# A change to a kernel

A Trainium2 kernel in Tile. Each change is traced through the code before it is run; then its result is given, and at the end why.

## The inputs

From the reference program:

~~~python
D_MODEL = 1024
BATCH = 1
SEQ = 512
DEPTH = 1
GRID_W = 64
CTX_LEN = 256
RWKV_HEADS = 8
RWKV_HEAD_DIM = 64
RWKV_WIDTH = RWKV_HEADS * RWKV_HEAD_DIM
DECAY_LORA = 64
ICLR_LORA = 64
GATE_LORA = 128
SGU_WIDTH = 512
SGU_GROUPS = 8
CHUNK = 128
N_EXPERTS = 32
TOP_K = 4
D_EXPERT = D_MODEL
SWIGLU_LIMIT = 7.0
SWIGLU_ALPHA = 1.702
ROW_BLOCK = 128
N_BRANCHES = 2
RMS_EPS = 1e-6
LN_EPS = 1e-5
GN_EPS = 64e-5
RWKV_SPLIT = (RWKV_WIDTH, RWKV_WIDTH, RWKV_WIDTH, DECAY_LORA, DECAY_LORA, ICLR_LORA, ICLR_LORA, GATE_LORA)
RWKV_COLS = 3 * RWKV_WIDTH + 2 * DECAY_LORA + 2 * ICLR_LORA + GATE_LORA
SGU_COLS = 2 * SGU_WIDTH
GATE_COLS = N_BRANCHES * D_MODEL
IN_COLS = RWKV_COLS + SGU_COLS + GATE_COLS
kernel_name = 'hybrid_rwkv7_chunksgu_moe_dit_layer'
_first_inputs = setup_inputs
_narrow_inputs = setup_inputs
~~~

The reference program's inputs, by name, type and shape:

~~~text
x: float32 [1, 512, 1024]
c: float32 [1, 1024]
ctx: float32 [1, 256, 1024]
c_ctx: float32 [1024]
w_ada: float32 [1, 1024, 6144]
b_ada: float32 [1, 6144]
norm1_g: float32 [1, 1024]
w_in: float32 [1, 1024, 4992]
shift_mu: float32 [1, 1920]
decay_w0: float32 [1, 2, 512]
decay_lora_b: float32 [1, 2, 64, 512]
iclr_a0: float32 [1, 2, 512]
iclr_lora_b: float32 [1, 2, 64, 512]
gate_lora_b: float32 [1, 128, 512]
k_k: float32 [1, 512]
k_a: float32 [1, 512]
r_k: float32 [1, 8, 64]
gn_w: float32 [1, 512]
gn_b: float32 [1, 512]
w_out_rwkv: float32 [1, 512, 1024]
sgu_ln_w: float32 [1, 512]
sgu_ln_b: float32 [1, 512]
sgu_w_spatial: float32 [1, 8, 128, 128]
sgu_b_spatial: float32 [1, 8, 128]
w_out_sgu: float32 [1, 512, 1024]
w_o: float32 [1, 1024, 1024]
norm2_g: float32 [1, 1024]
router_w: float32 [1, 1024, 32]
router_b: float32 [1, 32]
exp_w_gate: float32 [1, 32, 1024, 1024]
exp_b_gate: float32 [1, 32, 1024]
exp_w_up: float32 [1, 32, 1024, 1024]
exp_b_up: float32 [1, 32, 1024]
exp_w_down: float32 [1, 32, 1024, 1024]
exp_b_down: float32 [1, 32, 1024]
final_norm_g: float32 [1024]
~~~

## The kernel

This version passes the check below. Parts that the changes do not touch are left out, as marked.

~~~python
import math
from contextlib import ExitStack
import concourse.bass as bass
import concourse.tile as tile
from concourse import mybir
F32 = mybir.dt.float32
F32R = mybir.dt.float32r
BF = mybir.dt.bfloat16
I32 = mybir.dt.int32
U32 = mybir.dt.uint32
AF = mybir.ActivationFunctionType
OP = mybir.AluOpType
PSUM = bass.MemoryType.PSUM
DRAM = bass.MemoryType.DRAM
D = 1024
NCTX = 256
NLAT = 512
NT = NCTX + NLAT
NE = 32
ES = math.exp(-0.5)
FILLA = [2, 1, 1] * 16
UNIT = 6
NS0 = 8
TPOOL = 2
RAW = 6
NHOLD = 4
NHOLD2 = 4
XB = 3
NMM = 4
WLB = 3
PEV0, PEV1 = 99, 4
NW = [1, 2, 2, 0, 2, 0, 1, 2, 3, 2, 2, 2, 2]
PRE, PRE1 = (5, 9, 12), (12, 13, 14)
S_END, S_AB, S_SUB, NSUB, S_BON = 14, 14, 17, 4, 16
C_TRI = 0
C_MSK = C_TRI + 260
C_MSKC = C_MSK + 256
C_BLK = C_MSKC + 64
C_HS = C_BLK + 128
C_M01 = C_HS + 160
C_TRIS = C_M01 + 2
NEARLY = C_TRIS + 128
C_IOTA = 0
C_TOK = C_IOTA + 128
C_EB = C_TOK + 12
C_IOTA1 = C_EB + 32
NLATE = C_IOTA1 + 128
V_C = 0
V_N1 = V_C + 16
V_MU = V_N1 + 8
V_KK = V_MU + 15
V_KA = V_KK + 4
V_RK = V_KA + 4
V_GNW = V_RK + 4
V_GNB = V_GNW + 4
V_A0 = V_GNB + 4
NVEC = V_A0 + 8
def make_consts():
    import numpy as np
    c = np.zeros((128, NEARLY + NLATE), np.float32)
    p = np.arange(128)
    first = np.zeros((128, 148), np.float32)
    first[:, :128] = np.eye(128)
    same = (p[:, None] // 64 == p[None, :] // 64)
    for d in range(2):
        for b in range(2):
            for j in range(65):
                m = p % 64 < j if d == 0 else p % 64 >= j
                c[:, C_TRI + 130 * d + 65 * b + j] = np.where(p // 64 == b, 0.5 * (m - 0.5), 0.0)
# ... lines 70 to 76 stand in the diff
    c[:, C_BLK:C_BLK + 128] = same
    for pr in range(4):
        for h in range(2):
            c[64 * h:64 * h + 64, C_HS + 40 * pr + 2 * pr + h] = c[64 * h:64 * h + 64, C_HS + 40 * pr + 32 + 2 * pr + h] = 1.0
    for j in range(2):
        first[p % 32 == j, 128 + j] = 1.0
    for n in range(12):
        first[n, 130 + n] = first[32 + n, 130 + n] = 0.25
    c[:, C_M01] = (p // 32) % 2 == 0
    c[:, C_M01 + 1] = (p // 32) % 2 == 1
    for j in range(4):
        first[:, 142 + j] = p % 4 == j
    for j in range(2):
        first[:, 146 + j] = p % 2 == j
    l = c[:, NEARLY:]
    l[:, C_IOTA:C_IOTA + 128] = np.arange(128)
    l[:, C_IOTA1:C_IOTA1 + 128] = 1 + np.arange(128)
    c[:, C_TRIS:C_TRIS + 128] = p[:, None] < p[None, :]
    for i in range(4):
        l[:, C_TOK + 3 * i] = 128 * i
        l[:, C_TOK + 3 * i + 1] = p
        l[:, C_TOK + 3 * i + 2] = 1.0
    l[:, C_EB:C_EB + 32] = 1024.0 * np.arange(32)
    hst = np.zeros((40, 512), np.float32)
    for pr in range(4):
        for h in range(2):
            for j in range(0, 64, 32):
                hst[j + 2 * pr + h, 128 * pr + 64 * h:128 * pr + 64 * h + 64] = 1.0
    return c, hst, first
def layout(inp):
    import numpy as np
    g = {k: np.asarray(v) for k, v in inp.items()}
    a = {}
    c, hst, first = make_consts()
    a["first"] = first
    a["consts"] = c
    a["hst"] = hst
    pk = lambda v: np.ascontiguousarray(v.reshape(128, 8))
    ch = lambda v: np.ascontiguousarray(v.reshape(-1, 128).T)
    mu = g["shift_mu"][0]
    l0 = 1536
    mul = np.concatenate([mu[l0:l0 + 64], mu[l0 + 128:l0 + 192], mu[l0 + 64:l0 + 128], mu[l0 + 192:l0 + 256], mu[l0 + 256:], mu[512:1024], mu[1024:1536], mu[:512]])
    a["vec"] = np.concatenate([pk(g["c"][0]), pk(g["c_ctx"]), ch(g["norm1_g"][0]), ch(mul), ch(g["k_k"][0]), ch(g["k_a"][0]),
                               ch(g["r_k"][0].reshape(512)), ch(g["gn_w"][0]), ch(g["gn_b"][0]), ch(g["iclr_a0"][0].reshape(1024))], axis=1)
    assert a["vec"].shape == (128, NVEC)
    a["x"] = g["x"][0]
    a["ctx"] = g["ctx"][0]
    a["sgu_wT"] = np.ascontiguousarray(g["sgu_w_spatial"][0].transpose(2, 0, 1))
    for k in ("w_ada", "b_ada", "w_in", "decay_w0", "decay_lora_b", "iclr_lora_b", "gate_lora_b", "w_out_rwkv", "sgu_ln_w", "sgu_ln_b",
              "sgu_b_spatial", "w_out_sgu", "w_o", "norm2_g", "router_w", "router_b", "exp_w_gate", "exp_b_gate", "exp_w_up", "exp_b_up",
              "exp_w_down", "exp_b_down"):
        a[k] = g[k][0]
    a["final_norm_g"] = g["final_norm_g"]
    a["w_la"] = a["w_in"][:, l0:l0 + 256].reshape(1024, 2, 2, 64).transpose(0, 2, 1, 3).reshape(1024, 256)
    b = a["b_ada"].reshape(12, 512)
    a["b_ada"] = np.concatenate([b, np.zeros((20, 512), b.dtype), b])
    return {k: np.ascontiguousarray(v) for k, v in a.items()}
def bcast_rows(ap1d, n=128):
    return bass.AP(tensor=ap1d.tensor, offset=ap1d.offset, ap=[[0, n]] + [list(x) for x in ap1d.ap])
class K:
    def __init__(self, tc, A, out):
        self.tc, self.nc, self.A, self.out = tc, tc.nc, A, out
        self.rn = 2048
    def mm3(self, ps, aH, aL, bH, bL, first, last):
        mm = self.nc.tensor.matmul
        mm(ps, aH, bH, start=first, stop=False)
        mm(ps, aL, bH, start=False, stop=False)
        return mm(ps, aH, bL, start=False, stop=last)
    def load(self, ap, shape, tag="raw", eng=None):
        n = shape[0] * shape[1]
        t = self.ring.tile([128, self.rn], F32, name=tag)
        v = t[:, :n].rearrange("p (a b) -> p a b", a=shape[0])
        (eng or self.nc.sync).dma_start(v, ap)
        return v
    def split(self, raw, shape, pool_share=0.0):
        nc = self.nc
# ... lines 153 to 177 left out
    def ada_mm(self, n, ps):
        nc = self.nc
        nc.tensor.matmul(ps, self.sel4[:, n:n + 1].to_broadcast([44, 128]), self.bada, start=True, stop=False)
        for c in range(2):
            for h in range(2):
                raw = self.rB.tile([128, 1024], F32, name="raw").rearrange("p (a b) -> p a b", a=4)
                cs = slice(256 * c, 256 * c + 256)
# ... lines 185 to 203 left out
        one = keep.tile([128, 1], F32, name="one")
# ... lines 205 to 213 left out
    def row_stats(self, x, pool, rs, n=1024):
# ... lines 215 to 219 left out
        nc.scalar.activation(sd, ss, AF.Sqrt, bias=self.eps[:, 0:1], scale=1.0 / n)
# ... lines 221 to 233 left out
    def shift_lat(self, F, ps, m):
        nc = self.nc
        mu = lambda j: self.mu[:, j, m:m + 1]
        nc.scalar.activation(F, ps, AF.Copy, scale=mu(0))
        Fg = F.rearrange("p (r c) -> p r c", c=64)
        Pg = ps.rearrange("p (r c) -> p r c", c=64)
        st = nc.vector.scalar_tensor_tensor
        st(Fg[:, :, 1:], Pg[:, :, :63], mu(1), Fg[:, :, 1:], op0=OP.mult, op1=OP.add)
        st(Fg[:, :, :63], Pg[:, :, 1:], mu(2), Fg[:, :, :63], op0=OP.mult, op1=OP.add)
        st(F[:, 64:], ps[:, :448], mu(3), F[:, 64:], op0=OP.mult, op1=OP.add)
        st(F[:, :448], ps[:, 64:], mu(4), F[:, :448], op0=OP.mult, op1=OP.add)
    def shift_ctx(self, F, ps, m):
        nc = self.nc
        mu = lambda j: self.mu[:, j, m:m + 1]
        nc.scalar.activation(F, ps, AF.Copy, scale=mu(0))
        st = nc.vector.scalar_tensor_tensor
        st(F[:, 1:], ps[:, :255], mu(5), F[:, 1:], op0=OP.mult, op1=OP.add)
        st(F[:, :255], ps[:, 1:], mu(6), F[:, :255], op0=OP.mult, op1=OP.add)
# ... lines 252 to 265 left out
    def ada_row(self, j, tmp):
        nc = self.nc
        row = tmp.tile([1, 1024], F32, name="mrow", bufs=1)
        for h in range(2):
            hs = slice(512 * h, 512 * h + 512)
# ... lines 271 to 285 left out
    def start(self, pool, tmp, hcp):
# ... lines 287 to 293 left out
        mm = lambda *a, **kw: pe(nc.tensor.matmul, *a, **kw)
# ... lines 295 to 315 left out
        wa.append(aload(2, 1))
# ... lines 317 to 322 left out
        wa.append(aload(1, 0))
# ... lines 324 to 331 left out
        def ada_part(n, h, t, ps):
            if h == 0:
                mm(ps, self.sel4[:, n:n + 1].to_broadcast([44, 128]), self.bada, start=True, stop=False)
            for q in range(4):
                mm(ps[32 * q:32 * q + 32, :], self.sp[:, 4 * h + q, :], t[:, q, :], start=False, stop=(h == 1))
        def column(ms):
            ps = self.ps.tile([128, 16], F32, name="ada", bufs=1)
            for k in range(8):
                mm(ps[:, 2 * k:2 * k + 2], ms[k // 4][:, 128 * (k % 4):128 * (k % 4) + 128], self.sel2, start=True, stop=True)
# ... lines 341 to 370 left out
        for k in range(8):
            last = nc.scalar.activation(hH[:, k, :], xT[:, k, :], AF.Copy, scale=g1[:, k, 0:1])
# ... lines 373 to 393 left out
        wa.append(aload(1, 1))
        cx = wa_tile().rearrange("p a (b c) -> p (a b) c", b=2)
        def ctx_in(k):
# ... lines 397 to 400 left out
            for j in range(2):
                nc.scalar.activation(cx[:, k + j, :], ps[:, 256 * j:256 * j + 256], AF.Copy, scale=g1[:, k + j, 1:2])
# ... lines 403 to 431 left out
        for k in range(8):
            q = 32 * (k // 2)
            mm(pb[q:q + 32, 0:128], shp[:, k, :], gdr[:, k, :], start=(k % 2 == 0), stop=(k % 2 == 1))
        for k in range(8):
            q = 32 * (k // 2)
            mm(pb[q:q + 32, 128:384], shp[:, k, :], lar[:, k, :], start=(k % 2 == 0), stop=(k % 2 == 1))
# ... lines 438 to 443 left out
        for k in range(8):
            for d in range(2):
                ds = slice(128 * d, 128 * d + 128)
                pe(self.mm3, pcs[d][:, :256], H[:, k, ds], L[:, k, ds], self.cH[:, k, :], self.cL[:, k, :], k == 0, k == 7)
        for t in range(3):
            ts_ = slice(128 * t, 128 * t + 128)
            mm(pls[t], bH[:, ts_], oner.to_broadcast([128, 512]), start=False, stop=False)
            mm(pls[t], bL[:, ts_], oner.to_broadcast([128, 512]), start=False, stop=True)
# ... lines 452 to 464 left out
    def proj_rwkv(self, pool, tmp):
# ... lines 466 to 470 left out
        for dst, c0, m0, ctx in ((self.d_k, 512, 3, True), (self.d_v, 1024, 7, True), (self.d_r, 0, 11, False)):
            for c in range(2):
# ... lines 473 to 475 left out
                for h in range(2):
# ... lines 477 to 486 left out
                    if c0 == 512:
                        later.append(lambda t=t: self.kk_sum(k, t, tmp))
# ... lines 489 to 494 left out
    def kk_sum(self, k, t, tmp):
# ... lines 496 to 500 left out
        nc.scalar.activation(sq, k[:, t, :], AF.Square, scale=self.vec[:, V_KK + t:V_KK + t + 1])
        hs = self.cst[:, C_HS + 40 * t:C_HS + 40 * t + 40]
# ... lines 503 to 529 left out
    def rwkv_consts(self, pool):
        nc, A = self.nc, self.A
        self.tri = self.small.tile([128, 128], BF, name="tri")
        nc.gpsimd.tensor_copy(self.tri, self.cst[:, C_TRIS:C_TRIS + 128])
# ... lines 534 to 541 left out
        self.S = []
        for j in range(2):
            s = pool.tile([128, 2, 128], F32, name=f"S{j}")
            nc.gpsimd.memset(s, 0.0)
            self.S.append(s)
# ... lines 547 to 554 left out
    def tok0(self, sb, d):
        return 256 * (sb if d == 0 else (0, 2, 1)[sb])
    def both(self, x, sb):
        e = x[:, 0:1].ap
        s = [list(q) for q in e]
        t0, t1 = self.tok0(sb, 0), self.tok0(sb, 1)
        return bass.AP(tensor=x.tensor, offset=x.offset + t0, ap=[s[0], [t1 - t0, 2], [1, 256]])
    def pre_load(self, p):
        nc = self.nc
        W = self.W1
        G = self.P[p] = {}
        for n, src, bufs in (("k", self.d_k, 1), ("kk", self.d_kk, 1)):
            G[n] = W.tile([128, NT], F32, name="i_" + n, bufs=bufs)
            nc.sync.dma_start(G[n], src[p])
        G["r"] = W.tile([128, NLAT], F32, name="i_r")
        nc.sync.dma_start(G["r"], self.d_r[p])
        cs = slice(128 * p, 128 * p + 128)
        A = self.A
        G["dlb"] = W.tile([128, 2, 128], F32, name="dlb")
# ... lines 574 to 576 left out
        G["w0"] = W.tile([128, 2, 1, 128], F32, name="w0")
        nc.sync.dma_start(G["w0"], bass.AP(tensor=w0.tensor, offset=w0.offset + 128 * p, ap=[[0, 128], [512, 2], [128, 1], [1, 128]]))
        G["ilb"] = W.tile([128, 2, 128], F32, name="ilb")
        nc.gpsimd.memset(G["ilb"][0:64], 0.0)
        nc.sync.dma_start(G["ilb"][64:128], A["iclr_lora_b"].rearrange("d k c -> k d c")[:, :, cs])
        G["EM"] = W.tile([128, 2, 12], F32, name="EM")
    def pre(self, p, sb):
        nc = self.nc
        W = self.W1
        lat = sb > 0
        if sb == 0:
            self.pre_load(p)
        G = self.P[p]
        AR = G["AR", sb] = self.Wp[p % 2].tile([128, 2, 4, 128 if lat else 64], F32, name=f"AR{sb}")
        BK = G["BK", sb] = self.Wp[p % 2].tile([128, 2, 4, 128], F32, name=f"BK{sb}")
        sg = W.tile([128, 2, 2, 128], F32, name="sgz")
        zp = self.psR.tile([128, 2, 2, 128], F32, name="pre", bufs=2)
        for d in range(2):
            t0 = self.tok0(sb, d)
            for tt in range(2):
                nc.tensor.matmul(zp[:, d, tt, :], self.LA[d][:, t0 + 128 * tt:t0 + 128 * tt + 128], G["dlb"][:, d, :], start=True, stop=True)
        nc.vector.tensor_add(sg, zp, G["w0"].to_broadcast([128, 2, 2, 128]))
        nc.scalar.activation(sg, sg, AF.Tanh, scale=0.5)
        nc.vector.tensor_scalar_add(sg, sg, 1.0)
        ap_ = self.psR.tile([128, 2, 256], F32, name="pre", bufs=2)
        th = W.tile([128, 2, 256], F32, name="th")
        for d in range(2):
            t0 = self.tok0(sb, d)
            nc.tensor.matmul(ap_[:, d, :], G["ilb"][:, d, :], self.LA[d][:, t0:t0 + 256], start=True, stop=True)
        for d in range(2):
            nc.scalar.activation(th[:, d, :], ap_[:, d, :], AF.Tanh, scale=0.5, bias=self.a0h[:, 4 * d + p:4 * d + p + 1])
        kd = self.W0.tile([128, 2, 256], F32, name="bon", bufs=3) if sb == 1 else W.tile([128, 2, 256], F32, name="kd")
        nc.gpsimd.tensor_scalar(kd, th, self.kac[:, 0, p:p + 1], self.kac[:, 1, p:p + 1], op0=OP.mult, op1=OP.add)
        nc.gpsimd.tensor_mul(kd, kd, self.both(G["k"], sb))
        if sb == 1:
            G["KS"] = kd
        b = th
        kk2 = self.both(G["kk"], sb)
        nc.vector.scalar_tensor_tensor(b, th, 1.0, kk2, op0=OP.add, op1=OP.mult)
        c4 = lambda x: x.rearrange("p (c t) -> p c t", t=64)
        for d in range(2):
            t0 = self.tok0(sb, d)
            cp = self.psR.tile([128, 4, 65], F32, name="pre", bufs=2)
            for tt in range(2):
                nc.tensor.matmul(cp[:, 2 * tt:2 * tt + 2, :].rearrange("p b j -> p (b j)"), sg[:, d, tt, :],
                                 self.cst[:, C_TRI + 130 * d:C_TRI + 130 * d + 130], start=True, stop=True)
            E = W.tile([128, 4, 65], F32, name="EIE")
            nc.scalar.activation(E, cp, AF.Exp, scale=-ES)
            V = W.tile([128, 256], F32, name="EV")
            inc, exc = (slice(1, 65), slice(0, 64)) if d == 0 else (slice(0, 64), slice(1, 65))
            nc.scalar.activation(c4(V), cp[:, :, inc], AF.Exp, scale=ES)
            B0, K0 = (0, 64) if d == 0 else (64, 0)
            nc.vector.scalar_tensor_tensor(BK[:, d, :, B0:B0 + 64], c4(b[:, d, :]), -0.5, c4(V), op0=OP.mult, op1=OP.mult)
            nc.gpsimd.tensor_mul(BK[:, d, :, K0:K0 + 64], c4(kd[:, d, :]), c4(V))
            nc.vector.tensor_mul(AR[:, d, :, 0:64], E[:, :, exc], c4(G["kk"][:, t0:t0 + 256]))
            if lat:
                nc.vector.tensor_mul(AR[:, d, :, 64:128], E[:, :, inc], c4(G["r"][:, t0 - 256:t0]))
            last = 64 if d == 0 else 0
            nc.gpsimd.tensor_copy(G["EM"][:, d, t0 // 64:t0 // 64 + 4], E[:, :, last])
        if sb == 2:
            ks = G["KS"]
            fl = bass.AP(tensor=kd.tensor, offset=kd.offset + 256, ap=[list(kd.ap[0]), [-256, 2], [1, 256]])
            nc.gpsimd.tensor_add(ks, ks, fl)
    def pre_end(self, p):
        nc = self.nc
        W = self.W1
        W2 = self.Wp[p % 2]
        G = self.P[p]
        EM = G["EM"]
        F = G["F"] = W2.tile([128, 2, 12], F32, name="F")
        v = G["v"] = W2.tile([128, NT + 128], F32, name="i_v")
# ... lines 648 to 652 left out
        bk = W.tile([128, 128], F32, name="blkrk")
        nc.gpsimd.tensor_scalar(bk, self.cst[:, C_BLK:C_BLK + 128], self.vec[:, V_RK + p:V_RK + p + 1], None, op0=OP.mult)
# ... lines 655 to 664 left out
    def solve_ab(self, p, sb):
        nc = self.nc
        W = self.W1
        G = self.P[p]
        if sb == 0:
            G["Dg"] = W.tile([128, 32, 32], F32, name="Dg")
            G["Off"] = W.tile([128, 24, 32], F32, name="Off")
            nc.gpsimd.memset(G["Dg"][:, 24:, :], 0.0)
        Dg, Off = G["Dg"], G["Off"]
        AR, BK = G["AR", sb], G["BK", sb]
        for par in range(2):
            r = slice(64 * par, 64 * par + 64)
            ab = self.psR.tile([128, 4, 64], F32, name="pre", bufs=2)
            for i in range(4):
                c = 3 - i
                nc.tensor.matmul(ab[0:64, i, :], BK[r, 0, i, 0:64], AR[r, 0, i, 0:64], start=True, stop=True)
                nc.tensor.matmul(ab[64:128, i, :], AR[r, 1, c, 0:64], BK[r, 1, c, 64:128], start=True, stop=True)
            us = slice(8 * sb + 4 * par, 8 * sb + 4 * par + 4)
            nc.scalar.activation(Dg[:, us, :], ab[:, :, 0:32], AF.Copy, scale=self.cst[:, C_M01:C_M01 + 1])
            nc.vector.scalar_tensor_tensor(Dg[:, us, :], ab[:, :, 32:64], self.cst[:, C_M01 + 1:C_M01 + 2], Dg[:, us, :], op0=OP.mult, op1=OP.add)
            nc.scalar.copy(Off[:, us, :], ab[:, :, 32:64])
    def solve_sub(self, p, j0, j1):
        nc = self.nc
        W = self.W1
        G = self.P[p]
        if j0 == 0:
            M = G["M"] = W.tile([128, 32, 32], F32, name="Mu")
            T = G["T"] = W.tile([128, 32, 32], F32, name="Tu")
            nc.vector.transpose(M, G["Dg"].rearrange("p u c -> p c u"))
            nc.gpsimd.memset(T, 0.0)
            nc.gpsimd.memset(bass.AP(tensor=T.tensor, offset=T.offset, ap=[list(T.ap[0]), [33, 32]]), 1.0)
        M, T = G["M"], G["T"]
        for j in range(j0, j1):
            n, m = 31 - j, j + 1
            tmp = W.tile([128, 256], F32, name="tmpu", bufs=2)
            tv = tmp[:, :n * m].rearrange("p (a b) -> p a b", a=n)
            nc.vector.tensor_mul(tv, M[:, j + 1:, j:j + 1].to_broadcast([128, n, m]), T[:, j:j + 1, 0:m].to_broadcast([128, n, m]))
            nc.vector.tensor_add(T[:, j + 1:, 0:m], T[:, j + 1:, 0:m], tv)
    def solve_join(self, p, half):
        nc = self.nc
        W = self.W1
        G = self.P[p]
        TT = self.TT[p % 2]
        if half == 0:
            T = G["T"]
            TA = G["TA"] = W.tile([128, 32, 32], F32, name="Dg")
            TB = G["TB"] = W.tile([128, 32, 32], F32, name="Mu")
            nc.vector.transpose(TA.rearrange("p u r -> p r u"), T)
            nc.vector.transpose(TB.rearrange("p u c -> p c u"), T.rearrange("p r c -> p c r"))
            G["TT"] = TT
            nc.scalar.copy(TT[0:32, :, 0:32], TA[0:32, :24, :])
            nc.vector.tensor_copy(TT[32:64, :, 32:64], TA[32:64, :24, :])
            nc.scalar.copy(TT[64:96, :, 0:32], TB[64:96, :24, :])
            nc.vector.tensor_copy(TT[96:128, :, 32:64], TB[96:128, :24, :])
        TA, TB, Off = G["TA"], G["TB"], G["Off"]
        u0, n = 12 * half, 12
        us = slice(u0, u0 + n)
        q = self.psR.tile([128, 12, 32], F32, name="pre", bufs=2)
        for u in range(n):
            nc.tensor.matmul(q[32:64, u, :], Off[0:32, u0 + u, :], TB[0:32, u0 + u, :], start=True, stop=True, tile_position=(0, 32))
            nc.tensor.matmul(q[96:128, u, :], Off[64:96, u0 + u, :], TB[64:96, u0 + u, :], start=True, stop=True, tile_position=(64, 96))
        qs = W.tile([128, 12, 32], F32, name="qs")
        nc.scalar.copy(qs[32:64], q[32:64])
        nc.vector.tensor_copy(qs[96:128], q[96:128])
        o = self.psR.tile([128, 12, 32], F32, name="pre", bufs=2)
        for u in range(n):
            nc.tensor.matmul(o[0:32, u, :], qs[32:64, u, :], TA[32:64, u0 + u, :], start=True, stop=True, tile_position=(32, 0))
            nc.tensor.matmul(o[96:128, u, :], TA[96:128, u0 + u, :], qs[96:128, u, :], start=True, stop=True, tile_position=(96, 96))
        nc.scalar.copy(TT[0:32, us, 32:64], o[0:32])
        nc.vector.tensor_copy(TT[96:128, us, 0:32], o[96:128])
    def chain_prep(self, p, i):
        nc = self.nc
        W = self.W2
        G = self.P[p]
        sb = i // 4
        AR, BK = G["AR", sb], G["BK", sb]
        ch = (i % 4, 3 - i % 4)
        S = G["step", i] = {}
        gc = 3 - i if sb == 0 else 15 - i
        S["f"] = f = (G["F"][:, 0, i + 1:i + 2], G["F"][:, 1, gc:gc + 1]) if i < 11 else None
        bk = S["BKt"] = W.tile([128, 2, 128], F32, name="BKt", bufs=2)
# ... lines 746 to 752 stand in the diff
            nc.scalar.copy(bk, pt[:, 0:2])
        for d in range(2):
            t = self.tok0(sb, d) + 64 * ch[d] + 64 * d
# ... lines 756 to 779 stand in the diff
        G = self.P[p]
        sb = i // 4
        AR, TT = G["AR", sb], G["TT"]
        S = G["step", i]
        ch = (i % 4, 3 - i % 4)
# ... lines 785 to 794 stand in the diff
                nc.tensor.matmul(xp[64 * d:64 * d + 64].rearrange("p a b -> p (a b)"), AR[:, d, ch[d], 0:64], St[:, d, :], start=False, stop=True)
# ... lines 796 to 804 stand in the diff
        if i < 11:
            f = S["f"]
            if i > 0:
                FS = W.tile([128, 2, 128], F32, name="FS", bufs=2)
                for d in range(2):
                    nc.gpsimd.tensor_scalar(FS[:, d, :], St[:, d, :], f[d], None, op0=OP.mult)
            sp = self.psC.tile([128, 2, 128], F32, name="ch", bufs=2)
            for d in range(2):
                nc.tensor.matmul(sp[:, d, :], bk[:, d, :], uv[:, d, :], start=True, stop=True)
            for par in range(2):
                r = slice(64 * par, 64 * par + 64)
                if i == 0:
                    nc.vector.tensor_copy(Sn[r, :, r], sp[r, :, r])
                else:
                    nc.vector.tensor_add(Sn[r, :, r], sp[r, :, r], FS[r, :, r])
        if sb > 0:
            MM = S["MM"]
            if i == 4:
# ... lines 823 to 832 stand in the diff
                if sb == 1:
                    nc.scalar.copy(o, yp[:, d])
                else:
                    nc.vector.tensor_add(o, o, yp[:, d])
    def readout(self, p):
        nc = self.nc
        W = self.W2
        G = self.P[p]
        y = G["y"]
        blk = self.cst[:, C_BLK:C_BLK + 128]
        gl = W.tile([128, 128], F32, name="gl")
        nc.sync.dma_start(gl, self.A["gate_lora_b"][:, 128 * p:128 * p + 128])
        ps = self.psR.tile([128, 512], F32, name="pre", bufs=2)
        nc.tensor.matmul(ps, blk, y, start=True, stop=True)
        nc.vector.scalar_tensor_tensor(y, ps, -1.0 / 64, y, op0=OP.mult, op1=OP.add)
        sq = W.tile([128, 512], F32, name="gsq")
        nc.scalar.activation(sq, y, AF.Square)
        ps = self.psR.tile([128, 512], F32, name="pre", bufs=2)
        nc.tensor.matmul(ps, blk, sq, start=True, stop=True)
        nc.scalar.activation(sq, ps, AF.Sqrt, bias=self.eps[:, 2:3], scale=1.0 / 64)
        for q in range(4):
            nc.vector.reciprocal(sq[:, 128 * q:128 * q + 128], sq[:, 128 * q:128 * q + 128])
        pg = self.psR.tile([128, 512], F32, name="pre", bufs=2)
        nc.tensor.matmul(pg, gl, self.sg, start=True, stop=True)
        eng = nc.gpsimd if p < 3 else nc.vector
        eng.tensor_mul(y, y, sq)
        eng.tensor_scalar(y, y, self.vec[:, V_GNW + p:V_GNW + p + 1], self.vec[:, V_GNB + p:V_GNB + p + 1], op0=OP.mult, op1=OP.add)
        eng.tensor_add(y, y, G["bon"])
        nc.vector.tensor_mul(y, y, pg)
        if p < 3:
            nc.sync.dma_start(self.d_ya[p], y)
        else:
            nc.scalar.copy(self.yaH[:, p, :], y)
            nc.vector.tensor_sub(self.yaL[:, p, :], y, self.yaH[:, p, :])
    def rwkv(self, fill):
        todo = {}
        for q in range(1, 4):
            a = 12 * (q - 2)
            work = [(at, lambda q=q, sb=sb: self.pre(q, sb)) for sb, at in enumerate(PRE if q > 1 else PRE1)]
            work.append((S_END, lambda q=q: self.pre_end(q)))
            work += [(S_AB + sb, lambda q=q, sb=sb: self.solve_ab(q, sb)) for sb in range(3)]
            work += [(S_SUB + i, lambda q=q, i=i: self.solve_sub(q, 31 * i // NSUB, 31 * (i + 1) // NSUB)) for i in range(NSUB)]
            work += [(S_SUB + NSUB + h, lambda q=q, h=h: self.solve_join(q, h)) for h in range(2)]
            work.append((S_BON, lambda q=q: self.pre_bonus(q)))
            for at, f in work:
                todo.setdefault(a + at, []).append(f)
        for n in range(48):
            p, i = n // 12, n % 12
            self.chain_prep(p, i)
            for _ in range(FILLA[n]):
                next(fill, None)
            self.chain(p, i)
            for f in todo.get(n, []):
                f()
            if i == 11:
                if p == 3:
                    for _ in fill:
                        pass
                self.readout(p)
    def sgu(self, pool, tmp, step):
        nc, A = self.nc, self.A
        sb = A["sgu_b_spatial"]
        z = tmp.tile([128, 4, 512], F32, name="z")
        for c in range(4):
            H, L = self.split(self.wload(A["w_in"], 0, 8, 2432 + 128 * c, 128), (8, 128))
            pl, _ = self.proj_tile(H, L, lambda x, k: x[:, k, :], False)
            u = tmp.tile([128, 512], F32, name="u", bufs=3)
            nc.scalar.activation(u, pl, AF.Gelu)
            pt = self.ps.tile([128, 4, 128], F32, name="b1")
            for i in range(4):
                nc.tensor.transpose(pt[:, i, :], u[:, 128 * i:128 * i + 128], self.ident)
            nc.vector.tensor_copy(z[:, :, 128 * c:128 * c + 128], pt)
            step(NW[1 + c])
        def value(pr):
            H, L = self.split(self.wload(A["w_in"], 0, 8, 1920 + 128 * pr, 128), (8, 128))
            pl, _ = self.proj_tile(H, L, lambda x, k: x[:, k, :], False)
            u = tmp.tile([128, 512], F32, name="u", bufs=3)
            nc.scalar.activation(u, pl, AF.Gelu)
            return u
        lnw = tmp.tile([128, 512], F32, name="lnw")
        nc.sync.dma_start(lnw, bcast_rows(A["sgu_ln_w"]))
        lnb = tmp.tile([128, 512], F32, name="lnb")
        nc.sync.dma_start(lnb, bcast_rows(A["sgu_ln_b"]))
        us = [value(0), value(1), value(2)]
        for i in range(4):
            st = tmp.tile([128, 6], F32, name="bst", bufs=2)
            nc.vector.bn_stats(st, z[:, i, :])
            mv = tmp.tile([128, 2], F32, name="bmv", bufs=2)
            nc.vector.bn_aggr(mv, st)
            sd = tmp.tile([128, 1], F32, name="lsd", bufs=2)
            nc.scalar.activation(sd, mv[:, 1:2], AF.Sqrt, bias=self.eps[:, 1:2])
            rs = tmp.tile([128, 1], F32, name="lrs", bufs=2)
            nc.vector.reciprocal(rs, sd)
            nc.vector.tensor_scalar(z[:, i, :], z[:, i, :], mv[:, 0:1], rs, op0=OP.subtract, op1=OP.mult)
            nc.vector.tensor_mul(z[:, i, :], z[:, i, :], lnw)
            nc.gpsimd.tensor_add(z[:, i, :], z[:, i, :], lnb)
        self.prH = pool.tile([128, 4, 512], F32R, name="prH")
        self.prL = pool.tile([128, 4, 512], F32R, name="prL")
        for pr in range(4):
            u = us[pr]
            wsT = tmp.tile([128, 2, 128], F32, name="wsT", bufs=2)
            nc.sync.dma_start(wsT, A["sgu_wT"][:, 2 * pr:2 * pr + 2, :])
            bsp = tmp.tile([128, 1, 128], F32, name="bsp", bufs=2)
            for h in range(2):
                nc.sync.dma_start(bsp[64 * h:64 * h + 64], bass.AP(tensor=sb.tensor, offset=sb.offset + 128 * (2 * pr + h), ap=[[0, 64], [128, 1], [1, 128]]))
            ps = self.ps.tile([128, 4, 128], F32, name="acc")
            for n in range(4):
                for h in range(2):
                    g = 2 * pr + h
                    nc.tensor.matmul(ps[64 * h:64 * h + 64, n, :], z[:, n, 64 * g:64 * g + 64], wsT[:, h, :], start=True, stop=True)
            t = tmp.tile([128, 4, 128], F32, name="st")
            nc.vector.tensor_add(t, ps, bsp.to_broadcast([128, 4, 128]))
            tf = t.rearrange("p a b -> p (a b)")
            nc.vector.tensor_mul(tf, tf, u)
            nc.scalar.copy(self.prH[:, pr, :], tf)
            self.eng_sub(self.prL[:, pr, :], tf, self.prH[:, pr, :])
            if pr == 0:
                us.append(value(3))
            step(NW[5 + pr])
    def y_b(self, tmp, step):
        nc = self.nc
        w = self.A["w_out_sgu"].rearrange("(k p) c -> p k c", p=128)
        for c in range(4):
            H, L = self.split(self.load(w[:, :, 256 * c:256 * c + 256], (4, 256)), (4, 256))
            for o in range(2):
                ps = self.ps.tile([128, 512], F32, name="acc")
                for k in range(4):
                    os_ = slice(128 * o, 128 * o + 128)
# ... lines 961 to 965 left out
    def gate(self, j, o):
        nc = self.nc
        H, L = self.split(self.wload(self.A["w_in"], 0, 8, 2944 + 1024 * j + 128 * o, 128), (8, 128))
        ps = self.psC.tile([128, 512], F32, name="fill")
        if j == 1:
            y = self.W2.tile([128, 512], F32, name="ybi")
# ... lines 972 to 979 left out
        g = self.W2.tile([128, 512], F32, name="gt")
        nc.scalar.activation(g, ps, AF.Tanh, scale=0.5)
# ... lines 982 to 996 left out
    def merge_load(self, pool):
# ... lines 998 to 1004 left out
        for c in range(4):
            cs = slice(256 * c, 256 * c + 256)
# ... lines 1007 to 1014 left out
    def merge_gates(self, o):
# ... lines 1016 to 1019 left out
        self.gg.append((ga, gy))
    def merge(self, keep):
# ... lines 1022 to 1024 left out
        def part(o, k0, k1):
            if o not in acc:
                acc[o] = self.ps.tile([128, 512], F32, name="acc", bufs=6)
            os_ = slice(128 * o, 128 * o + 128)
# ... lines 1029 to 1045 left out
    def wo_load(self, c):
        w = self.A["w_o"].rearrange("(k p) c -> p k c", p=128)
        cs = slice(256 * c, 256 * c + 256)
        H = self.mbW.tile([128, 8, 256], F32R, name="wh", bufs=4)
        L = self.mbW.tile([128, 8, 256], F32R, name="wh", bufs=4)
        for h in range(2):
            ks = slice(4 * h, 4 * h + 4)
# ... lines 1053 to 1058 left out
    def project_out(self, c, H, L, tiles=range(4)):
        nc = self.nc
        cs = slice(256 * c, 256 * c + 256)
        for i in tiles:
            ps = self.ps.tile([128, 256], F32, name="acc", bufs=6)
            for k in range(8):
                ts_ = slice(128 * i, 128 * i + 128)
# ... lines 1066 to 1084 left out
        self.sums = tmp.tile([128, 3, 32], BF, name="sums")
# ... lines 1086 to 1088 left out
        self.tiles = {}
    def route_shift(self):
# ... lines 1091 to 1093 left out
        for k in range(8):
            nc.tensor.matmul(ps, shT[:, k, :].to_broadcast([128, 128]), rw[:, k, :], start=(k == 0), stop=(k == 7))
        nc.vector.tensor_add(rb, rb, ps)
    def route_x(self, i, c0, c1):
# ... lines 1098 to 1101 left out
        T = self.tiles[i]
        cs = slice(256 * c0, 256 * c1)
# ... lines 1104 to 1108 left out
    def route_T(self, i, c0, c1):
        nc = self.nc
        tmp, _, _, rw, _, _ = self.rt
        T = self.tiles[i]
# ... lines 1113 to 1124 left out
    def route_tile(self, i):
# ... lines 1126 to 1129 left out
        T = self.tiles[i]
# ... lines 1131 to 1133 left out
        nc.scalar.activation(sd[:, 1:2], sd[:, 0:1], AF.Sqrt, bias=self.eps[:, 0:1], scale=1.0 / 1024)
# ... lines 1135 to 1144 left out
        nc.vector.tensor_tensor(oh[:, i], iota[:, :32].rearrange("p (k e) -> p k e", k=1).to_broadcast([128, 4, 32]),
                                ixf[:, :4].rearrange("p (k e) -> p k e", e=1).to_broadcast([128, 4, 32]), op=OP.is_equal)
# ... lines 1147 to 1154 left out
        ts_ = slice(128 * i, 128 * i + 128)
# ... lines 1156 to 1175 left out
    def counts(self, pool):
# ... lines 1177 to 1179 left out
        ch = self.moe.tile([128, 4, 32], BF, name="ch")
        nc.vector.tensor_scalar(ch, self.pm, 0.0, None, op0=OP.is_ge)
        for j in range(4):
            nc.tensor.matmul(pc, self.ones, ch[:, j, :], start=(j == 0), stop=(j == 3))
# ... lines 1184 to 1192 left out
    def weights(self, pool):
# ... lines 1194 to 1197 left out
        nc.vector.tensor_sub(ex, mx[:, :, 0:4], mx[:, :, 0:1].to_broadcast([128, 4, 4]))
# ... lines 1199 to 1204 left out
        nc.vector.tensor_mul(self.wts, ex, sm.to_broadcast([128, 4, 4]))
# ... lines 1206 to 1208 left out
        nc.vector.tensor_add(pe, self.pos, eb.rearrange("p (a e) -> p a e", a=1).to_broadcast([128, 4, 32]))
        dst = moe.tile([128, 4, 4], F32, name="dst")
        t = self.scratch(4, 4, 32)
        nc.vector.tensor_mul(t, oh, pe.rearrange("p a (b e) -> p a b e", b=1).to_broadcast([128, 4, 4, 32]))
# ... lines 1213 to 1216 left out
        nc.vector.tensor_mul(t, oh, eb.rearrange("p (a b e) -> p a b e", a=1, b=1).to_broadcast([128, 4, 4, 32]))
# ... lines 1218 to 1255 left out
    def slot_table(self, pool):
# ... lines 1257 to 1260 left out
        for i in range(4):
            for k in range(4):
                nc.gpsimd.indirect_dma_start(out=self.d_tab, out_offset=bass.IndirectOffsetOnAxis(ap=self.slot[:, i, k:k + 1], axis=0),
# ... lines 1264 to 1266 left out
    def down_bias(self, pool, oh):
# ... lines 1268 to 1271 left out
        nc.vector.tensor_mul(u, oh, self.wts.rearrange("p a (k b) -> p a k b", b=1).to_broadcast([128, 4, 4, 32]))
# ... lines 1273 to 1289 left out
    def expert_raw(self, e, n):
        A = self.A
# ... lines 1292 to 1321 left out
    def block(self, ps, xs, k0, w, first, last):
        mm = self.nc.tensor.matmul
        xH, xL = xs
        wh, wl = w
        for kk in range(2):
            for c in range(2):
                cs = slice(1024 * kk + 512 * c, 1024 * kk + 512 * c + 512)
                mm(ps[:, c, :], xH[:, k0 + kk, :], wh[:, cs], start=first and kk == 0, stop=False)
                mm(ps[:, c, :], xL[:, k0 + kk, :], wh[:, cs], start=False, stop=False)
        for kk in range(2):
            for c in range(2):
                cs = slice(1024 * kk + 512 * c, 1024 * kk + 512 * c + 512)
                mm(ps[:, c, :], xH[:, k0 + kk, :], wl[:, cs], start=False, stop=last and kk == 1)
    def x_tiles(self):
        return [self.moex.tile([128, 8, 128], F32R, name=n, bufs=XB) for n in ("xH", "xL")]
    def gather_x(self, p, xT):
        nc = self.nc
        oh = self.moex.tile([128, 4, 2, 128], F32R, name="xg", bufs=2)
        io = self.late[:, C_IOTA1:C_IOTA1 + 128].rearrange("p (a b s) -> p a b s", a=1, b=1).to_broadcast([128, 4, 2, 128])
        pm = self.pm1[:, :, 2 * p:2 * p + 2].rearrange("p i (e s) -> p i e s", s=1).to_broadcast([128, 4, 2, 128])
# ... lines 1342 to 1356 left out
    def x_rows(self, e):
        t = self.xg[e] = self.moex.tile([128, 1024], F32, name="xg", bufs=2)
        self.nc.gpsimd.indirect_dma_start(out=t, out_offset=None, in_=self.d_h2, in_offset=bass.IndirectOffsetOnAxis(ap=self.slots[:, e:e + 1], axis=0))
    def x_turn(self, e, q, xT):
# ... lines 1361 to 1369 left out
        ks = slice(4 * q, 4 * q + 4)
# ... lines 1371 to 1373 left out
    def bias_mm(self, ps, e, w):
        for c in range(2):
            self.nc.tensor.matmul(ps[:, c, :], self.selE[:, w, e:e + 1].to_broadcast([128, 128]), self.bias[:, 512 * c:512 * c + 512], start=True, stop=False)
    def gate_sig(self, E):
# ... lines 1378 to 1380 left out
        nc.scalar.activation(sg, g, AF.Relu, scale=-1.0, bias=self.eps[:, 4:5])
        nc.scalar.activation(sg, sg, AF.Sigmoid, scale=-1.702, bias=self.eps[:, 5:6])
# ... lines 1383 to 1408 left out
    def expert_bias(self, tmp, m):
        nc, A = self.nc, self.A
        self.bias = m.tile([128, 1024], F32R, name="bias", bufs=1)
        for c in range(2):
            cs = slice(512 * c, 512 * c + 512)
# ... lines 1414 to 1529 left out
    def last_table(self):
# ... lines 1531 to 1535 left out
        io = self.late[:, C_IOTA:C_IOTA + 128].rearrange("p (a s) -> p a s", a=1).to_broadcast([128, 4, 128])
        nc.vector.tensor_tensor(oh, io, self.pm[:, :, NE - 1:NE].to_broadcast([128, 4, 128]), op=OP.is_equal)
        nc.vector.tensor_mul(oh, oh, self.wlast.to_broadcast([128, 4, 128]))
# ... lines 1539 to 1544 left out
    def x_load(self, j):
        nc = self.nc
        for i, n in ((2 * j, "xH"), (2 * j + 1, "xL")):
            x = self.moex.tile([128, 1024], F32, name=n, bufs=XB)
            nc.sync.dma_start(x, self.d_xn[128 * i:128 * i + 128, :])
            self.xf.append(x)
# ... lines 1551 to 1557 left out
    def finish(self, y):
        nc = self.nc
        yg = {}
        for i in range(4):
            for k in range(4):
# ... lines 1563 to 1565 left out
                nc.gpsimd.indirect_dma_start(out=yg[i, k], out_offset=None, in_=self.d_y, in_offset=bass.IndirectOffsetOnAxis(ap=self.dsti[:, i, k:k + 1], axis=0))
        for i in range(4):
# ... lines 1568 to 1570 left out
            for k in range(2):
                nc.scalar.activation(dg[:, k, :], self.ident, AF.Copy, scale=self.wts[:, i, k:k + 1])
            for c in range(2):
                cs = slice(512 * c, 512 * c + 512)
# ... lines 1575 to 1582 left out
            for c in range(n):
                cs = slice(1024 // n * c, 1024 // n * (c + 1))
# ... lines 1585 to 1587 left out
    def final_norm(self, i, pool, o, n=1):
# ... lines 1589 to 1592 left out
        part = [slice(1024 // n * c, 1024 // n * (c + 1)) for c in range(n)]
# ... lines 1594 to 1597 left out
        nc.scalar.activation(rs, ss[:, 0:1], AF.Sqrt, bias=self.eps[:, 0:1], scale=1.0 / 1024)
        nc.vector.reciprocal(rs, rs)
        for c in range(n):
            if i < TPOOL and pool is self.moe:
                nc.scalar.activation(o[:, part[c]], x[:, part[c]], AF.Copy, scale=rs[:, 0:1])
# ... lines 1603 to 1606 left out
    def overflow(self, tmp):
        nc, tc, A = self.nc, self.tc, self.A
        ds = bass.ds
        rv = nc.values_load(self.maxc[0:1, 0:1], min_val=0, max_val=512)
        with tc.If(rv > 128):
# ... lines 1612 to 1617 left out
            with tc.For_i(0, NE, 1) as e:
                pme = tmp.tile([128, 4], F32, name="o_pme")
                nc.sync.dma_start(pme, self.d_pm[ds(e, 1)].rearrange("a p i -> p (a i)"))
                for b in range(1, 4):
# ... lines 1622 to 1624 left out
                    io = self.late[:, C_IOTA:C_IOTA + 128].rearrange("p (a s) -> p a s", a=1).to_broadcast([128, 4, 128])
                    nc.vector.tensor_tensor(oh, io, pmb.to_broadcast([128, 4, 128]), op=OP.is_equal)
# ... lines 1627 to 1633 left out
                    nc.gpsimd.indirect_dma_start(out=xg, out_offset=None, in_=self.d_h2, in_offset=bass.IndirectOffsetOnAxis(ap=ii[:, 0:1], axis=0))
# ... lines 1635 to 1639 left out
                    for h in range(2):
                        gu = []
                        for w, n in ((0, "gate"), (1, "up")):
# ... lines 1643 to 1652 left out
                            gu.append(v)
# ... lines 1654 to 1656 left out
                        nc.scalar.activation(sg, g, AF.Sigmoid, scale=1.702)
# ... lines 1658 to 1678 left out
            for i in range(4):
# ... lines 1680 to 1682 left out
                for k in range(4):
                    nc.gpsimd.indirect_dma_start(out=y, out_offset=None, in_=d2, in_offset=bass.IndirectOffsetOnAxis(ap=self.dst2[:, i, k:k + 1], axis=0))
# ... lines 1685 to 1688 left out
    def dyn_row(self, b, e, c0, n):
        return b[bass.ds(e, 1), c0:c0 + n].to_broadcast([128, n])
    def build(self):
        tc, nc = self.tc, self.nc
        with ExitStack() as st:
            ent = st.enter_context
# ... lines 1695 to 1716 left out
            self.early = er(tc.tile_pool(name="early", bufs=1, side="right"))
            self.cst = self.early.tile([128, NEARLY], F32, name="cst")
# ... lines 1719 to 1723 left out
            with tc.tile_pool(name="ring", bufs=2) as self.ring:
                with tc.tile_pool(name="hC", bufs=1) as hcp:
                    self.ps = psA.enter_context(tc.tile_pool(name="psA", bufs=2, space=PSUM))
                    with tc.tile_pool(name="tmpA", bufs=2) as tmp, tc.tile_pool(name="psS", bufs=1, space=PSUM) as self.psS:
# ... lines 1728 to 1730 left out
                        with self.after(self.last_ada):
                            nc.sync.dma_start(self.cst, self.A["consts"][:, :NEARLY])
                            nc.sync.dma_start(self.late, self.A["consts"][:, NEARLY:])
                    with tc.tile_pool(name="tmpB", bufs=1) as tmp, tc.tile_pool(name="psK", bufs=1, space=PSUM) as self.psK:
# ... lines 1735 to 1743 left out
            with tc.tile_pool(name="wk1b", bufs=1, side="right") as self.W1:
                work = [lambda sb=sb: self.pre(0, sb) for sb in range(3)] + [lambda: self.pre_end(0)]
                work += [lambda sb=sb: self.solve_ab(0, sb) for sb in range(3)]
# ... lines 1747 to 1753 left out
                with tc.tile_pool(name="pr", bufs=1) as pool:
                    with tc.tile_pool(name="tmpC", bufs=1) as tmp:
                        self.sgu(pool, tmp, step)
                    with tc.tile_pool(name="tmpD", bufs=1) as tmp:
# ... lines 1758 to 1761 left out
            self.W2 = er(tc.tile_pool(name="wk2", bufs=1, side="right"))
            w1 = ExitStack()
            self.W1 = w1.enter_context(tc.tile_pool(name="wk1", bufs=1, side="right"))
# ... lines 1765 to 1770 left out
            with tc.tile_pool(name="psC", bufs=1, space=PSUM) as self.psC:
# ... lines 1772 to 1796 left out
            with tc.tile_pool(name="tmpG", bufs=1) as tmp:
# ... lines 1798 to 1827 left out
            with tc.tile_pool(name="moe", bufs=1) as self.moe:
                self.experts()
            with tc.tile_pool(name="ovf", bufs=1) as tmp:
                self.overflow(tmp)
def kernel(**inputs):
# ... lines 1833 to 1837 left out
    A = {}
    for k, v in arrays.items():
        A[k[3:-5]] = nc.dram_tensor(k, v.shape, mybir.dt.from_np(v.dtype), kind="ExternalInput").ap()
# ... lines 1841 to 1845 left out
~~~

## The check

Each version is built for the chip and then run in the instruction-level simulator with its race detector on. The run must end, and the outputs must be finite and agree with the reference within bounds. A version can fail by a data race, a semaphore race, a deadlock, NaN or inf, wrong values, a read of memory that it has not written, or a refusal by the build. The simulator fills memory that was never written with NaN and refuses most reads of bytes that still belong to an earlier tile. Tile gives a tile its slot at its first write; tiles of one tag take their slots in the order in which the code first writes them, while other ready work may be reordered; a deadlock over slots is found when the kernel is built. The race detector takes semaphore waits and drains, with what follows from them, as order. Queue order serves between TensorE's matmuls and transposes, except in the row-tile case below; on another engine it does not order a compute instruction's write after an earlier compute instruction's read, whatever the distance. It also counts as data races, when nothing orders them, two engines on one PSUM bank and 32-partition quadrant, reads included; two matmuls from different row tiles of one tiling mode into one bank and quadrant; and two Pool instructions in which different Q7 cores both read or both write the same 16 partitions, the cores being counted from each operand's start partition. A wait on an engine's compute instruction covers its earlier compute instructions. Most reads of SBUF or PSUM bytes last written under another tensor's name are refused, padding included.

## Change 1, to the kernel above

~~~diff
--- before.py
+++ after.py
@@ -70,7 +70,7 @@
     s = (p % 64)[:, None]
     t = np.arange(64)[None, :]
     for d, (st, inc) in enumerate(((s < t, s <= t), (s > t, s >= t))):
-        c[:, C_MSK + 128 * d:C_MSK + 128 * d + 64] = st
+        c[:, C_MSK + 128 * d:C_MSK + 128 * d + 64] = st & ((p // 64 == 1 - d)[:, None])
         c[:, C_MSK + 128 * d + 64:C_MSK + 128 * d + 128] = inc
     c[:64, C_MSKC:C_MSKC + 64] = (s > t)[:64]
     c[64:, C_MSKC:C_MSKC + 64] = (s < t)[64:]
@@ -746,7 +746,7 @@
         uv = S["UV"] = W.tile([128, 2, 128], F32, name="UV", bufs=2)
         pt = self.psC.tile([128, 4, 128], F32, name="prep")
         if f:
-            bf = W.tile([128, 2, 128], F32, name="BKf", bufs=2)
+            bf = W.tile([128, 2, 128], F32, name="BKf", bufs=1)
             for d in range(2):
                 nc.scalar.activation(bf[:, d, :], BK[:, d, ch[d], :], AF.Copy, scale=f[d])
                 nc.tensor.transpose(pt[:, d, :], bf[:, d, :], self.ident)
@@ -756,24 +756,25 @@
             nc.tensor.transpose(pt[:, 2 + d, :], G["v"][:, t:t + 128], self.ident)
         nc.scalar.copy(uv[64:128, 0], pt[64:128, 2])
         nc.scalar.copy(uv[0:64, 1], pt[0:64, 3])
-        mm0 = self.psC.tile([128, 2, 512], F32, name="mm")
-        mm = mm0[:, :, 0:256].rearrange("p a (d t) -> p a d t", d=2)
+        mm = self.psC.tile([128, 2, 2, 128], F32, name="mm")
         if sb == 0:
             AK = S["AK"] = W.tile([128, 2, 64], F32, name="AK")
             for par in range(2):
                 r = slice(64 * par, 64 * par + 64)
-                nc.tensor.matmul(mm[64:128, par, 0, 0:64], BK[r, 0, ch[0], 64:128], AR[r, 0, ch[0], 0:64], start=True, stop=True)
-                nc.tensor.matmul(mm[0:64, par, 0, 0:64], BK[r, 1, ch[1], 0:64], AR[r, 1, ch[1], 0:64], start=True, stop=True)
-            nc.vector.tensor_mul(AK, mm[:, :, 0, 0:64], self.cst[:, C_MSKC:C_MSKC + 64].rearrange("p (a t) -> p a t", a=1).to_broadcast([128, 2, 64]))
+                nc.tensor.matmul(mm[64:128, 0, par, 0:64], BK[r, 0, ch[0], 64:128], AR[r, 0, ch[0], 0:64], start=True, stop=True)
+                nc.tensor.matmul(mm[0:64, 0, par, 0:64], BK[r, 1, ch[1], 0:64], AR[r, 1, ch[1], 0:64], start=True, stop=True)
+            nc.vector.tensor_mul(AK, mm[:, 0, :, 0:64], self.cst[:, C_MSKC:C_MSKC + 64].rearrange("p (a t) -> p a t", a=1).to_broadcast([128, 2, 64]))
         else:
+            AZ = W.tile([128, 2, 2, 128], F32, name="ARz", bufs=1)
+            a0, a1 = AR[:, 0, ch[0], :], AR[:, 1, ch[1], :]
+            both = bass.AP(tensor=a0.tensor, offset=a0.offset, ap=[list(a0.ap[0]), [a1.offset - a0.offset, 2], [1, 128]])
+            for par in range(2):
+                nc.scalar.activation(AZ[:, :, par, :], both, AF.Copy, scale=self.cst[:, C_BLK + 64 * par:C_BLK + 64 * par + 1])
             MM = S["MM"] = W.tile([128, 2, 2, 128], F32, name="MM", bufs=2)
             for d in range(2):
-                for par in range(2):
-                    r = slice(64 * par, 64 * par + 64)
-                    nc.tensor.matmul(mm[:, par, d, :], BK[r, d, ch[d], :], AR[r, d, ch[d], :], start=True, stop=True)
-            mm2 = mm0[:, :, 0:256]
-            msk = self.cst[:, C_MSK:C_MSK + 256].rearrange("p (a b) -> p a b", a=1)
-            nc.vector.tensor_mul(MM.rearrange("p a d t -> p a (d t)"), mm2, msk.to_broadcast([128, 2, 256]))
+                nc.tensor.matmul(mm[:, d].rearrange("p a t -> p (a t)"), BK[:, d, ch[d], :], AZ[:, d].rearrange("p a t -> p (a t)"), start=True, stop=True)
+            msk = self.cst[:, C_MSK:C_MSK + 256].rearrange("p (d a t) -> p d a t", d=2, a=1)
+            nc.vector.tensor_mul(MM, mm, msk.to_broadcast([128, 2, 2, 128]))
     def chain(self, p, i):
         nc = self.nc
         W = self.W2
@@ -785,10 +786,10 @@
         St, Sn = self.S[(i + 1) % 2], self.S[i % 2]
         uv, bk = S["UV"], S["BKt"]
         xp = self.psC.tile([128, 2, 64], F32, name="ch", bufs=2)
-        for d in range(2):
-            r = slice(64, 128) if d == 0 else slice(0, 64)
-            for par in range(2):
-                ak = S["AK"][r, par, :] if sb == 0 else S["MM"][r, par, d, 0:64]
+        for par in range(2):
+            for d in range(2):
+                r = slice(0, 128) if sb > 0 else slice(64, 128) if d == 0 else slice(0, 64)
+                ak = S["AK"][r, par, :] if sb == 0 else S["MM"][:, d, par, 0:64]
                 nc.tensor.matmul(xp[64 * d:64 * d + 64, par, :], ak, uv[r, d, 64 * par:64 * par + 64], start=(par == 0), stop=(i == 0 and par == 1))
         if i > 0:
             for d in range(2):
@@ -796,9 +797,9 @@
         Xs = W.tile([128, 2, 64], F32, name="Xs", bufs=2)
         nc.vector.tensor_copy(Xs, xp)
         up = self.psC.tile([128, 2, 64], F32, name="ch", bufs=2)
-        for d in range(2):
-            r = slice(64 * d, 64 * d + 64)
-            for par in range(2):
+        for par in range(2):
+            for d in range(2):
+                r = slice(64 * d, 64 * d + 64)
                 nc.tensor.matmul(up[r, par, :], TT[r, 8 * sb + 4 * par + i % 4, :], Xs[r, par, :], start=True, stop=True)
         nc.scalar.copy(uv[0:64, 0].rearrange("p (b v) -> p b v", b=2), up[0:64])
         nc.vector.tensor_copy(uv[64:128, 1].rearrange("p (b v) -> p b v", b=2), up[64:128])
@@ -823,10 +824,11 @@
                 G["y"] = W.tile([128, NLAT], F32, name="ysum")
             yp = self.psC.tile([128, 2, 64], F32, name="ch", bufs=2)
             for d in range(2):
-                nc.tensor.matmul(yp[:, d, :], St[:, d, :], AR[:, d, ch[d], 64:128], start=True, stop=False)
+                nc.tensor.matmul(yp[:, d, :], St[:, d, :], AR[:, d, ch[d], 64:128], start=(d == 0), stop=False)
+            for d in range(2):
                 for par in range(2):
                     r = slice(64 * par, 64 * par + 64)
-                    nc.tensor.matmul(yp[r, d, :], uv[:, d, r], MM[:, par, d, 64:128], start=False, stop=True)
+                    nc.tensor.matmul(yp[r, d, :], uv[:, d, r], MM[:, d, par, 64:128], start=False, stop=(d == 1))
             for d in range(2):
                 t = self.tok0(sb, d) + 64 * ch[d] - 256
                 o = G["y"][:, t:t + 64]
~~~

### Trace

1. The hunks in order.
- Constants: the strict half of `C_MSK` is zeroed outside partition half `1-d`.
- `BKf`: `bufs` goes from 2 to 1.
- `mm` in `psC`: `[128,2,512]` becomes `[128,2,2,128]`. In the `sb == 0` branch the `par` index moves from the bank axis to the third axis. The `sb > 0` branch gains the SBUF tile `ARz`, two ScalarE copies and one full-row matmul per `d`. `MM` becomes `[p,d,par,t]`.
- `xp`: loops swapped. For `sb > 0` the contraction covers all 128 rows of `MM` and `uv`.
- `up`: loops swapped.
- `yp`: `start` only on `d == 0`, and the `uv` matmuls come after both `St` matmuls.

2. Banks of `mm`. The old tile held 2 × 512 × 4 = 4096 bytes per partition, two banks, with `par = 0` at byte 0 and `par = 1` at byte 2048. The new tile holds 2 × 2 × 128 × 4 = 2048 bytes, one bank. `mm[:, 0, 0, 0:64]` is bytes 0 to 255 and `mm[:, 0, 1, 0:64]` is bytes 512 to 767, both inside that single bank.

3. The `sb == 0` loop by hand, p = 0, i = 0, `ch = (0, 3)`. A matmul's row tile follows the start partition of its operands (the Trainium skill, "TensorE: Matmul & The Clock Gate").
- M1: par 0, operands on partitions 0:64, output partitions 64:128, bytes 0 to 255.
- M2: par 0, rows 0:64, output partitions 0:64, bytes 0 to 255.
- M3: par 1, rows 64:128, output partitions 64:128, bytes 512 to 767.
- M4: par 1, rows 64:128, output partitions 0:64, bytes 512 to 767.

All four have K = 64 and M = 64, so they share one tiling mode. M1 and M3 write quadrants 2 and 3 of the same bank from row tiles 0 and 64. M2 and M4 do the same on quadrants 0 and 1.

4. Does anything order M1 before M3? They write disjoint bytes and neither reads the other's output. No instruction of another engine lies between them: the only reader is `nc.vector.tensor_mul(AK, mm[:, 0, :, 0:64], ...)`, which follows all four. Their inputs `AR` and `BK` come from `pre`, so the waits on them say nothing about M1 finishing. Two TensorE writes to one PSUM tile get queue order only, and the check does not accept queue order across row tiles of one tiling mode in one bank and quadrant. The Trainium skill, "PSUM — Partial Sum Buffer", states that different row tiles may not reach one bank together, that software must synchronise them, and that two such writes into one bank and quadrant raise a collision. The old code met this rule through the 2048-byte step on `par`, which the change removes. This is a PSUM bank race. It occurs at i = 0 to 3 of every p, first at n = 0.

5. Is the same pattern in untouched code? In `solve_ab` the tile `ab` is allocated inside `for par`, so each row half has its own tile. In `solve_join`, `q[32:64]` and `q[96:128]` differ in both row tile and quadrant. In the old `xp` loop, d = 0 uses rows 64:128 into partitions 0:64, and d = 1 uses rows 0:64 into partitions 64:128. In none of these do two row tiles of one mode meet on a quadrant of one tile, so none of them weakens step 4.

6. `AK` values. All four matmuls use `start=True, stop=True`. M3 clears the bits of M1's quadrants but leaves the data, and nothing accumulates there later. The read covers 128 partitions × 2 × 64 columns, all written in this step. The arithmetic is the same as before.

7. `ARz`. `C_BLK + 0` is 1 on partitions 0:64 and `C_BLK + 64` is 1 on 64:128, so `AZ[:, d, par, :]` is `AR` with the other head's rows zeroed. At i = 4, `ch = (0, 3)`: `a0` is at offset 0 and `a1` at 512 + 384 = 896. At i = 7, `ch = (3, 0)`: the offsets are 384 and 512, a step of 128. Both stay inside the 1024-element row, which `pre` writes in full when `lat` holds. The two copies fill all of `AZ` before the matmul reads it. The product over 128 rows equals the old 64-row product per `par`. Each matmul has N = 256 into half the bank, from the full row tile. The mask is indexed by `d` and broadcast over `par`, which matches `[p,d,par,t]`.

8. The wider read of `uv` in `xp`, i ≥ 4. `chain_prep` writes only `uv[64:128, 0]` and `uv[0:64, 1]`. The halves `uv[0:64, 0]` and `uv[64:128, 1]` are written in `chain`, after `up`, which depends on `xp`. The new `uv[0:128, d, ...]` therefore reads those halves first. With `bufs=2` the slot at i = 4 holds what the `UV` tile of i = 2 left there. The new mask zeroes `MM` on those rows (d = 0 keeps partitions 64:128 only), so finite leftovers would cancel numerically. The check, however, refuses most reads of bytes still belonging to an earlier tile. This is a probable second fault, of the stale-read kind, first met at n = 4.

9. `xp` flags. The order is (par 0, d 0) start, (par 0, d 1) start, then the two par 1 matmuls without start. Each `d` owns two quadrants, so the second start leaves the first's bits alone. The par 1 matmuls overwrite columns whose bits are clear, and the later `St` matmul adds onto set bits. For `sb == 0`, each quadrant sees only one of the 64-row tiles.

10. `up`. The row range and the output range are both `64*d`, so each quadrant pair is written from one row tile. Every matmul starts and stops by itself, and the swap changes no value.

11. `yp`. The d = 0 `St` matmul clears the whole bank on all four quadrants and sets columns 0:64. The d = 1 matmul finds its bits clear, overwrites columns 64:128 and sets them. The four `uv` matmuls then add. `MM[:, d, par, 64:128]` uses the unchanged inclusive mask. `uv` is complete by then, through the two copies out of `up`.

12. Slots and space. `bf` is written by ScalarE and released after its two transposes in the same `chain_prep`, and the next write comes one step later, so one slot forms no cycle. `AZ` is likewise released by its two matmuls. SBUF in `wk2` loses 1024 bytes and gains 2048, a net 1024 bytes per partition. The total cannot be formed because pool lines are left out. PSUM shrinks by one bank.

13. Forecast. The cross-row-tile writes M1/M3 and M2/M4 into the one bank of `mm` are unordered on every schedule and come at the first chain step, n = 0. The stale read of `uv` needs `sb > 0`, and the chain reaches it only at n = 4, after the state of steps 0 to 3. A build refusal over 1 KiB of SBUF is possible but not shown by the printed lines. The run is expected to fail first with a data race on the `mm` bank.

Verdict before the run: it fails with a data race (chance of passing: 3 in 100).

### Result

The version failed with a data race.

~~~text
PsumBankConflict: PSUM bank conflict (core 0): PE WRITE(mm_2706) and the earlier PE WRITE(mm_2706) both use PSUM bank 1, partitions 64-95, and nothing orders them: the earlier instruction is PE instruction #1404 and engine PE is only synchronized with PE instructions through #1401. PSUM collision: two Tensor Engine matmuls from different row tiles (stationary operands at SBUF partitions 0 and 64, tiling mode 64x64) write the same PSUM bank quadrant (partitions 64-127 and 64-127) without ordering. The PE array runs different row tiles of one tiling mode concurrently; on trn2 this is NRT error 1004 (PSUM_COLLISION) at 4 or more fp32 columns per matmul and silently wrong sums at 1-2 columns.
Prior Instruction I-2708 :  PE Matmult out=[dt.float32@mm_2706_set+32768:[[512, 64], [1, 64]]] in=[dt.float32@AR0_1659_set:[[512, 64], [1, 64]], dt.float32@BK0_1660_set+64:[[1024, 64], [1, 64]]] start_tensor_calc=True stop_tensor_calc=True tile_size=(64, 64) tile_position=(0, 64) 
Current Instruction I-2710 :  PE Matmult out=[dt.float32@mm_2706_set+32896:[[512, 64], [1, 64]]] in=[dt.float32@AR0_1659_set+32768:[[512, 64], [1, 64]], dt.float32@BK0_1660_set+65600:[[1024, 64], [1, 64]]] start_tensor_calc=True stop_tensor_calc=True tile_size=(64, 64) tile_position=(64, 64) 
~~~

## Trying a fix

Steps 2 to 4 found this. `mm_2706` is the one-bank `mm`: I-2708 is M1 (stationary partition 0, tile position (0, 64)), I-2710 is M3 (stationary partition 64, position (64, 64)), 128 words further on, both on partitions 64-127. Masked full-row operands keep one bank; step 8's `uv` halves also need a write.

~~~diff
--- before.py
+++ after.py
@@ -755,20 +755,19 @@
             t = self.tok0(sb, d) + 64 * ch[d] + 64 * d
             nc.tensor.transpose(pt[:, 2 + d, :], G["v"][:, t:t + 128], self.ident)
-        nc.scalar.copy(uv[64:128, 0], pt[64:128, 2])
-        nc.scalar.copy(uv[0:64, 1], pt[0:64, 3])
+        nc.scalar.copy(uv, pt[:, 2:4])
         mm = self.psC.tile([128, 2, 2, 128], F32, name="mm")
+        w = 64 if sb == 0 else 128
+        AZ = W.tile([128, 2, 2, w], F32, name="ARz", bufs=1)
+        a0, a1 = AR[:, 0, ch[0], :], AR[:, 1, ch[1], :]
+        both = bass.AP(tensor=a0.tensor, offset=a0.offset, ap=[list(a0.ap[0]), [a1.offset - a0.offset, 2], [1, w]])
+        for par in range(2):
+            nc.scalar.activation(AZ[:, :, par, :], both, AF.Copy, scale=self.cst[:, C_BLK + 64 * par:C_BLK + 64 * par + 1])
         if sb == 0:
             AK = S["AK"] = W.tile([128, 2, 64], F32, name="AK")
             for par in range(2):
-                r = slice(64 * par, 64 * par + 64)
-                nc.tensor.matmul(mm[64:128, 0, par, 0:64], BK[r, 0, ch[0], 64:128], AR[r, 0, ch[0], 0:64], start=True, stop=True)
-                nc.tensor.matmul(mm[0:64, 0, par, 0:64], BK[r, 1, ch[1], 0:64], AR[r, 1, ch[1], 0:64], start=True, stop=True)
+                nc.tensor.matmul(mm[64:128, 0, par, 0:64], BK[:, 0, ch[0], 64:128], AZ[:, 0, par, :], start=True, stop=True)
+                nc.tensor.matmul(mm[0:64, 0, par, 0:64], BK[:, 1, ch[1], 0:64], AZ[:, 1, par, :], start=True, stop=True)
             nc.vector.tensor_mul(AK, mm[:, 0, :, 0:64], self.cst[:, C_MSKC:C_MSKC + 64].rearrange("p (a t) -> p a t", a=1).to_broadcast([128, 2, 64]))
         else:
-            AZ = W.tile([128, 2, 2, 128], F32, name="ARz", bufs=1)
-            a0, a1 = AR[:, 0, ch[0], :], AR[:, 1, ch[1], :]
-            both = bass.AP(tensor=a0.tensor, offset=a0.offset, ap=[list(a0.ap[0]), [a1.offset - a0.offset, 2], [1, 128]])
-            for par in range(2):
-                nc.scalar.activation(AZ[:, :, par, :], both, AF.Copy, scale=self.cst[:, C_BLK + 64 * par:C_BLK + 64 * par + 1])
             MM = S["MM"] = W.tile([128, 2, 2, 128], F32, name="MM", bufs=2)
             for d in range(2):
~~~

All four `sb == 0` matmuls now contract over 128 rows from one row tile, so queue order serves, and the zeroed head rows leave the products unchanged. `ARz` keeps its slot size and `mm` its single bank. Copying `pt[:, 2:4]` writes all of `uv` before `xp` reads it; the masked rows then cancel, provided the padding of `i_v` is finite, which is likely but rests on left-out lines. The accumulation flags of `yp` are the remaining risk. Chance of passing: 86 in 100.

The patched version passed the check.

The run confirms the patched version as a whole; it was not run on a chip. The patch cures the collision: each `sb == 0` matmul uses all 128 rows, and `mm` keeps one bank. It gives up the 64-row matmuls there and adds the two masking ScalarE copies at each `sb == 0` step; the `sb > 0` steps already had them. That the padding of `i_v` is finite was a guess at left-out lines, which the finite outputs support. The wider `uv` copy was not tested alone.

## Why change 1 failed

The deciding rule is in the Trainium skill, "PSUM — Partial Sum Buffer": row tiles of one tiling mode must not write one bank and quadrant unsynchronised, even at disjoint columns. That page measures error 1004 from 4 fp32 columns per matmul. These write 64, so a chip would be harmed too (not run). Before the change, the 512-float step on `par` protected these lines by giving each row tile its own bank.

The trace in hindsight. The forecast was right, and steps 2 to 4 decided it. The message does not name `p`; its offsets fit `ch[0] = 0`, so likely the first chain step. Step 8's stale read of `uv` was never run by itself: the race came first, and the patched version writes those halves before `xp` reads them. Its "`UV` tile of i = 2" assumed that slots alternate. Step 12 rested on left-out pool lines; the first run reaching the simulator settles that the extra 1024 bytes fit.

To carry over. When a PSUM tile is shrunk or its axes are reordered, recompute the bank and quadrant of every matmul output in every branch that uses the tile, and check that matmuls of one tiling mode whose operands start on different partitions do not meet there without a wait.
